# A change to a kernel

A Trainium2 kernel in raw Bass. Each change is traced through the code before it is run; then its result is given, and at the end why.

## The inputs

From the reference program:

~~~python
D_MODEL = 1024
BATCH = 1
SEQ = 512
DEPTH = 1
GRID_W = 64
CTX_LEN = 256
D_MIX = D_MODEL
RET_DIM = 64
RET_WIDTH = D_MIX // 2
RET_HEADS = RET_WIDTH // RET_DIM
RWKV_DIM = 64
RWKV_WIDTH = D_MIX - RET_WIDTH
RWKV_HEADS = RWKV_WIDTH // RWKV_DIM
DECAY_LORA = 64
ICLR_LORA = 64
GATE_LORA = 128
CHUNK = 128
CONV_W = 3
N_EXPERTS = 16
EC_CAPACITY = 2
D_EXPERT = D_MODEL
ROPE_BASE = 10000.0
NORM_EPS = 1e-6
RWKV_GN_EPS = 64e-5
RET_COLS = 5 * RET_WIDTH
RWKV_SPLITS = (RWKV_WIDTH, RWKV_WIDTH, RWKV_WIDTH, DECAY_LORA, DECAY_LORA, ICLR_LORA, GATE_LORA, GATE_LORA)
RWKV_COLS = sum(RWKV_SPLITS)
D_IN = RET_COLS + RWKV_COLS
DEPTH_2 = 2
N_MIXERS = 3
HEAD_DIM = 64
EPS = 1e-6
NEG_INF = -1e30
A_HEADS = D_MODEL // HEAD_DIM
A_WINDOWS = (128, 512, 2048)
A_DILATIONS = (1, 4, 16)
A_GROUPS = len(A_WINDOWS)
ROPE_THETA = 500000.0
ROPE_DIMS = HEAD_DIM // 4
B_CONV_WIDTH = 3
C_Q_HEADS = D_MODEL // HEAD_DIM
C_KV_HEADS = 4
C_THETA = 10000.0
Q_BLOCK = 128
D_FF = 4 * D_MODEL
def setup_inputs(seed=0):
    out = dict(first_inputs(seed))
    for name, value in second_inputs(seed + 1).items():
        if name != "x":
            out[name + "_2"] = value
    return out
def setup_inputs(seed=0):
    import zlib
    import numpy as np
    out = dict(_drawn_inputs(seed))
    spreads = {}
    factors = {'rwkv_lnx_b': 8.0,
     'norm1_2': 2.787,
     'a_q_gain_2': 8.0,
     'a_k_gain_2': 8.0,
     'norm2_2': 3.792}
    for name, (base, spread) in spreads.items():
        noise = np.random.default_rng([zlib.crc32(name.encode()), seed]).standard_normal(out[name].shape)
        drawn = base * np.exp(spread * noise) if base else spread * noise
        out[name] = __import__('jax').numpy.asarray(drawn.astype(out[name].dtype))
    for name, factor in factors.items():
        out[name] = (out[name] * factor).astype(out[name].dtype)
    return out
~~~

## The kernel

This version passes the check below. Parts that the changes do not touch are left out, as marked.

~~~python
from contextlib import ExitStack
import numpy as np
import concourse.bass as bass
from concourse import mybir
F32 = mybir.dt.float32
F32R = mybir.dt.float32r
U32 = mybir.dt.uint32
ALU = mybir.AluOpType
ACT = mybir.ActivationFunctionType
AX = mybir.AxisListType.X
P = 128
D = 1024
KD = D // P
T = 512
TC = 256
TA = T + TC
NT = T // P
NTC = TC // P
HD = 64
CH = 64
# ... lines 21 to 29 left out
CAP = 2 * T // E_N
FF = 4 * D
GRID_W = 64
SLOTS = 5
PW = 256
ROWS = 2
WIDE = 512
HK = KD // 2
HALO = 64
# ... lines 39 to 41 left out
class Tally:
    def __init__(self, sem):
        self.sem, self.n = sem, 0
# ... lines 45 to 48 left out
    def mark(self, ins):
        self.n += 1
        ins.then_inc(self.sem, 1)
    def settle(self, eng):
        eng.wait_ge(self.sem, self.n)
class Stream:
    def __init__(self, nc, slots, lo, hi, full, used, hi_ready, lo_ready, formed):
        self.nc, self.slots, self.lo, self.hi = nc, slots, lo, hi
        self.full, self.used, self.hi_ready, self.lo_ready, self.formed = full, used, hi_ready, lo_ready, formed
        self.panels, self.landed, self.shape, self.slot, self.before = [], [], [], [], []
        self.items, self.split = [], []
# ... lines 60 to 64 left out
    def add_slots(self, slots, full):
        first = len(self.items)
# ... lines 67 to 70 left out
        return len(self.slots)
    def add_single_slots(self, n, full):
        first = self.add_slots([None] * n, full) - n
        self.holder[first:] = [float("inf")] * n
        return list(range(first, first + n))
    def place(self, pieces, shape, n_slot, ends, slot=None):
        p = len(self.panels)
        s = min(range(n_slot), key=lambda i: self.holder[i]) if slot is None else slot
        self.slot.append(s)
        self.before.append(self.holder[s] if self.counts[s] else -1)
        if self.holder[s] != float("inf"):
            self.holder[s] = ends
        self.counts[s] += 16 * len(pieces)
        self.panels.append(pieces)
# ... lines 85 to 93 stand in the diff
            units = [(self.hi_at + i) % HI_UNITS for i in range(n)]
            self.hi_at = (self.hi_at + n) % HI_UNITS
            item.hi = units[0] * HI_UNIT
            item.hi_before = max(self.hi_holder[i] for i in units)
            for i in units:
                self.hi_holder[i] = len(self.items)
# ... lines 100 to 112 stand in the diff
    def add_matrix(self, w, rows, c0, c1, split=True, n_slot=SLOTS):
        for c in range(c0, c1, PW):
            self.add((w[rows:rows + D, c:min(c + PW, c1)], 0), split=split, n_slot=n_slot)
    def add_wide(self, w, rows, c0, c1):
        for c in range(c0, c1, WIDE):
            for r in range(rows, rows + D, D // 2):
                self.add((w[r:r + D // 2, c:c + WIDE], 0), row=WIDE)
    def add_seven(self, w, rows, turn):
        t = len(self.items)
        pair = [self.place(((w[rows:rows + D // 2, c:c + WIDE], 0),), (HK, WIDE, WIDE), SLOTS, end) for c, end in ((0, t + 1), (WIDE, t + 5))]
        part = lambda buf, c, r: self.view(buf(self.slot[pair[c]]), pair[c])[:, r::2]
        raw = lambda c, r: lambda: part(lambda s: self.slots[s], c, r)
        low = lambda c, r: lambda: part(lambda s: self.lo[:, s], c, r)
        own = lambda i: (lambda: self.own[:, i], lambda: self.own_lo[:, i])
# ... lines 127 to 151 stand in the diff
        V.tensor_tensor(t2, b22, t1, ALU.subtract).then_inc(self.formed, 1)
        dve.wait_ge(self.formed, group.n + 3)
        V.tensor_tensor(t4, b21, t2, ALU.subtract).then_inc(self.formed, 1)
    def view(self, buf, p, used=False):
        k, row, w = self.shape[p]
        v = buf[:, 0:k * row].rearrange("p (k n) -> p k n", k=k)
        return v[:, :, 0:w] if used else v
    def hi_view(self, item):
        k, row, w = item.shape
        return self.hi[:, item.hi:item.hi + k * row].rearrange("p (k n) -> p k n", k=k)
    def load_until(self, sp, n):
        while self.loaded < len(self.panels) and self.before[self.loaded] < n and self.slot[self.loaded] in self.open_slots:
# ... lines 164 to 166 left out
            for src, c in self.panels[p]:
                if c is None:
                    sp.dma_start(self.slots[s], src).then_inc(self.full[s], 16)
# ... lines 170 to 174 left out
    def round_next(self, act):
        item = self.items[self.split[self.rounded]]
        w = item.shape[2]
        if item.formed:
            act.wait_ge(self.formed, item.formed)
        else:
            act.wait_ge(self.full[self.slot[item.panel]], self.landed[item.panel])
        if item.hi_before >= 0:
            act.wait_ge(self.used, item.hi_before + 1)
        self.nc.scalar.copy(self.hi_view(item)[:, :, 0:w], item.raw()[:, :, 0:w]).then_inc(self.hi_ready, 1)
        self.rounded += 1
    def round_until(self, act, n):
        while self.rounded < len(self.split) and self.split[self.rounded] < n:
            self.round_next(act)
    def round_behind(self, act, n, stop):
        while self.rounded < len(self.split) and self.split[self.rounded] < stop and self.items[self.split[self.rounded]].hi_before < n:
            self.round_next(act)
    def reduce_until(self, pool, n):
        while self.reduced < len(self.split) and self.split[self.reduced] < n:
            q = self.reduced
            item = self.items[self.split[q]]
            w = item.shape[2]
# ... lines 197 to 204 stand in the diff
        pe.wait_ge(self.full[self.slot[item.panel]], self.landed[item.panel])
        self.taken += 1
        return item.raw()
    def take_split(self, pe):
        item = self.items[self.taken]
        pe.wait_ge(self.lo_ready, item.order + 1)
        self.taken += 1
        return self.hi_view(item), item.lo()
    def take_split_parts(self, pe):
        item = self.items[self.taken]
        self.taken += 1
        def part(b):
            pe.wait_ge((self.hi_ready, self.lo_ready)[b], item.order + 1)
            return item.lo() if b else self.hi_view(item)
# ... lines 219 to 227 left out
def dense_behind(nc, dst, left, right, ready, stop=KD):
# ... lines 229 to 242 left out
def consts():
# ... lines 244 to 248 left out
    row, column = i[:, None] % CH, i[None, 0:CH]
# ... lines 250 to 277 left out
    own = gamma[2 * np.arange(4)[None] + (i // HD)[:, None]]
# ... lines 279 to 321 left out
def front(nc, g, a, h_all):
    sem, st = g.sem, g.stream
# ... lines 324 to 340 left out
    step = Tally(sem("front_steps"))
    rows = param_rows(a)
    g.col = {}
    for n, group in enumerate(rows):
# ... lines 345 to 348 left out
    halves = (slice(0, 2), slice(64, 66))
    n_tile = NT + NTC
    with ExitStack() as tmp, nc.Block() as block:
        sb = lambda n, s: tmp.enter_context(nc.sbuf_tensor(n, s, F32))
        raw = sb("param_rows", [P, 3, P])
# ... lines 354 to 356 left out
        junk, warm = sb("pre_mix_sq", [P, 2, D]), sb("pre_mix_warm", [P, 1])
        xn = sb("pre_mix_xn", [P, n_tile, D])
# ... lines 359 to 371 left out
        def _(pool):
            nc.gpsimd.memset(raw[:], EPS).then_inc(padded, 1)
            nc.gpsimd.memset(g.ones[:], 1.0)
        @block.scalar
        def _(act):
            act.dma_start(g.ident[:], a["c_ident"]).then_inc(loaded[0], 16)
            act.wait_ge(padded, 1)
            for n, group in enumerate(rows):
                at = 0
                for name, k, src in group:
                    if name.endswith("_al"):
                        act.dma_start(raw[at:at + 1, n, 0:64], src.rearrange("(k n) -> k n", k=1)).then_inc(loaded[1], 16)
                    else:
                        act.dma_start(raw[at:at + k, n, :], src.rearrange("(k n) -> k n", n=P)).then_inc(loaded[min(n, 1)], 16)
# ... lines 386 to 393 left out
            for n, x in enumerate(tiles):
# ... lines 395 to 397 left out
                nc.scalar.activation(junk[:, n % 2, :], x, ACT.Square, accum_out=ms[:, n:n + 1]).then_inc(squares, 1)
# ... lines 399 to 403 left out
            for i in range(2 * KD):
# ... lines 405 to 408 left out
                nc.scalar.copy(h_all[:, i % KD, (lat, ctx)[i // KD]], acc[i % 3][:, 0:nt * P]).then_inc(kept_turned, 1)
        @block.tensor
        def _(pe):
            def turn(i):
# ... lines 413 to 421 left out
            nc.tensor.transpose(params[:, 0, :], raw[:, 0, :], g.ident[:]).then_inc(params_turned, 1)
            pe.wait_ge(silu_ready, 1)
            for n in range(n_panel):
# ... lines 425 to 427 left out
                mod_panel(nc, g, part[n % 2], w, halves).then_inc(st.used, 1)
# ... lines 429 to 443 left out
        def _(dve):
# ... lines 445 to 454 left out
            def normed(n):
                dve.wait_ge(rooted, n + 1)
                step.link(dve, V.reciprocal(rs[:, n:n + 1], rt[:, n:n + 1]))
                V.tensor_scalar(xn[:, n, :], tiles[n], rs[:, n:n + 1], None, ALU.mult).then_inc(scaled, 1)
# ... lines 459 to 477 left out
class FrontTail:
    def __init__(self, nc, g, h_all, h_hi, h_lo):
        self.nc, self.g, self.h_all, self.h_hi, self.h_lo = nc, g, h_all, h_hi, h_lo
        self.modulated = g.sem("pre_mix_modulated")
        self.rounded = g.sem("pre_mix_rounded")
# ... lines 483 to 489 left out
    def round(self, act, i):
        k, t, _ = self.tokens(i)
        act.wait_ge(self.modulated, i + 1)
        self.nc.scalar.copy(self.h_hi[:, k, t], self.h_all[:, k, t]).then_inc(self.rounded, 1)
    def reduce(self, dve, i):
        k, t, _ = self.tokens(i)
        dve.wait_ge(self.rounded, i + 1)
        self.nc.vector.tensor_tensor(self.h_lo[:, k, t], self.h_all[:, k, t], self.h_hi[:, k, t].bitcast(F32), ALU.subtract).then_inc(self.reduced, 1)
class TokenNorm:
    def __init__(self, nc, g, tmp, name, x, banks, gain, permuted, out=None, shift=None, hi=None, lo=None, xn=None, junk=None):
        sb = lambda n, s: tmp.enter_context(nc.sbuf_tensor(name + n, s, F32))
        self.nc, self.g, self.x, self.banks, self.gain, self.shift = nc, g, x, banks, gain, shift
        self.out, self.hi, self.lo = out, hi, lo
        self.order = "c (j p) -> c j p" if permuted else "c (p j) -> c j p"
        self.x_ready = g.sem(name + "_x_ready")
        self.squared = g.sem(name + "_squares")
# ... lines 506 to 508 left out
        self.rounded = g.sem(name + "_rounded")
        self.written = g.sem(name + "_written")
        self.odd_written = g.sem(name + "_odd_written") if hi is None else None
        self.step = Tally(g.sem(name + "_steps"))
        self.junk = sb("_sq", [P, 2, D]) if junk is None else junk
        self.xn = sb("_xn", [P, NT, 2, D // 2]) if xn is None else xn
        self.ms, self.rt, self.rs = (sb(n, [P, NT]) for n in ("_ms", "_rt", "_rs"))
    def square(self, act, j):
        act.wait_ge(self.x_ready, j + 1)
        if j >= 2:
            act.wait_ge(self.squared, j - 1)
        self.nc.scalar.activation(self.junk[:, j % 2], self.x[:, j], ACT.Square, accum_out=self.ms[:, j:j + 1]).then_inc(self.squared, 1)
# ... lines 521 to 523 left out
    def scale(self, dve, j):
# ... lines 525 to 527 left out
        halves = self.x[:, j].rearrange("p (c t) -> p c t", c=2)
        self.nc.vector.tensor_scalar(self.xn[:, j], halves, c, None, ALU.mult).then_inc(self.scaled, 1)
    def turn(self, pe, then=None, busy=(0, 0, 0)):
# ... lines 531 to 562 left out
    def lower(self, dve, k):
        src = self.banks[k % len(self.banks)]
        dve.wait_ge(self.rounded, k + 1)
        self.nc.vector.scalar_tensor_tensor(self.lo[:, k], src, self.gain(k), self.hi[:, k].bitcast(F32), ALU.mult, ALU.subtract).then_inc(self.written, 1)
# ... lines 567 to 575 left out
class PostNorm:
    def __init__(self, nc, g, tmp, name, col, y, row, banks):
        sb = lambda n, s: tmp.enter_context(nc.sbuf_tensor(name + n, s, F32))
        self.nc, self.g, self.col, self.y, self.row, self.banks = nc, g, col, y, row, banks
# ... lines 580 to 582 left out
        self.squared = g.sem(name + "_squares")
# ... lines 584 to 586 left out
        self.step = Tally(g.sem(name + "_steps"))
        self.diag = sb("_diag", [P, KD, P])
        self.junk = sb("_sq", [P, 2, 512])
# ... lines 590 to 609 left out
    def square(self, act, j, c, acc):
        n = self.ahead(j, c)
        if n >= 2:
            act.wait_ge(self.squared, n - 1)
        self.nc.scalar.activation(self.junk[:, n % 2], acc, ACT.Square, accum_out=self.ms[:, j, c:c + 1]).then_inc(self.squared, 1)
# ... lines 615 to 626 left out
    def add(self, dve, j, x, x_ready):
        c = self.rs[:, j:j + 1]
        dve.wait_ge(self.rooted, j + 1)
        self.step.link(dve, self.nc.vector.reciprocal(c, self.rt[:, j:j + 1]))
        dve.wait_ge(self.taken, self.ahead(j, 1) + 1)
        halves = x[:, j].rearrange("p (c t) -> p c t", c=2)
        self.nc.vector.scalar_tensor_tensor(halves, self.y[:, j], c, halves, ALU.mult, ALU.add).then_inc(x_ready, 1)
def retention_inputs(nc, g, tail, hT, q_tok, k_tok, v_tok, gates, rope, loads):
    sem, st = g.sem, g.stream
# ... lines 636 to 641 left out
    step = Tally(sem("ret_rope_steps"))
    with ExitStack() as tmp, nc.Block() as block:
# ... lines 644 to 654 left out
        def _(pe):
            def first(r):
# ... lines 657 to 743 left out
def retention_states(nc, g, q_tok, k_tok, v_tok, qT, kT, S, fade, hop):
    sem = g.sem
# ... lines 746 to 749 left out
    step = Tally(sem("ret_state_steps"))
    n_chunk = NTC + NT
    jobs = [(x, hp) for hp in range(4) for x in "qk"]
    with ExitStack() as tmp, nc.Block() as block:
# ... lines 754 to 757 left out
        def _(pe):
            def turn(n):
# ... lines 760 to 818 left out
def retention(nc, g, tmp, qT, kT, v_tok, gates, S, near, reach, latT):
    sem, p0 = g.sem, g.stream.taken
# ... lines 821 to 824 left out
    squared = sem("ret_squared")
# ... lines 826 to 830 left out
    step = Tally(sem("ret_norm_steps"))
# ... lines 832 to 842 left out
    by_half = lambda x: x.rearrange("p (b i t) -> p b i t", b=2, i=2)
# ... lines 844 to 906 left out
        V = nc.vector
# ... lines 908 to 962 left out
def conv(nc, dve, step, g, idx, out, parts, n=P):
    w = [x[0:n] for x in conv_taps(g, idx)]
    for src, t0, ln in parts:
        step.mark(nc.vector.tensor_scalar(out[0:n, t0:t0 + ln], src[0:n], w[1], None, ALU.mult))
    step.settle(dve)
    for src, t0, ln in parts:
# ... lines 969 to 971 left out
    for src, t0, ln in parts:
# ... lines 973 to 976 left out
    sem, st = g.sem, g.stream
    p0 = st.taken
    lat, ctx = slice(TC, TA), slice(0, TC)
    step = Tally(sem("rw_conv_steps"))
# ... lines 981 to 984 left out
    banks = [(5, 0, 1, 2), (3, 4, 5, 0), (1, 2, 3, 4), (5, 0, 1, 2)]
# ... lines 986 to 1102 left out
class RwkvPrep:
    def __init__(self, nc, g, hp, f, low, par, restart, temps, banks):
        nm = f"rw{hp}_"
        self.nc, self.g, self.hp, self.f, self.low, self.par, self.restart = nc, g, hp, f, low, par, restart
        self.banks = banks
# ... lines 1108 to 1121 left out
        self.step = Tally(g.sem(nm + "prep_steps"))
# ... lines 1123 to 1159 left out
        dst = (self.sg + (self.ic,))[i]
# ... lines 1161 to 1193 left out
        V = self.nc.vector
# ... lines 1195 to 1197 left out
        V = self.nc.vector
# ... lines 1199 to 1203 left out
        V, sg, (e0, e1, e2) = self.nc.vector, self.sg[d], self.ex[d]
# ... lines 1205 to 1215 left out
        V, f = self.nc.vector, self.f
# ... lines 1217 to 1221 left out
        V = self.nc.vector
# ... lines 1223 to 1230 left out
        V, f, (e0, e1, e2) = self.nc.vector, self.f, self.ex[d]
# ... lines 1232 to 1236 left out
    def carries(self, dve, d):
        V, f = self.nc.vector, self.f
        NB = TA // CH
        dve.wait_ge(self.exps_out, 4 * d + 1)
        self.step.link(dve, V.tensor_tensor(f.pe[:, d], f.pc[:, d], f.pn[:, d], ALU.mult))
        for s0, s1, n0 in ((0, NB - 1, 1),) if d == 0 else ((1, NBC, 0), (NBC + 1, NB, NBC), (0, 1, NB - 1)):
# ... lines 1243 to 1245 left out
class RwkvOut:
    def __init__(self, nc, g, hp, f, low, par, latT, banks):
        nm = f"rwo{hp}_"
        self.nc, self.g, self.hp, self.f, self.low, self.par, self.latT, self.banks = nc, g, hp, f, low, par, latT, banks
# ... lines 1250 to 1253 left out
        self.squared = g.sem(nm + "squared")
# ... lines 1255 to 1259 left out
        self.step = Tally(g.sem(nm + "steps"))
# ... lines 1261 to 1297 left out
    def finish(self, dve, i):
        V, step, d = self.nc.vector, self.step, i // 3
# ... lines 1300 to 1307 left out
        if i % 3 == 0:
            dve.wait_ge(self.rooted, d + 1)
            ins = V.scalar_tensor_tensor(y, y, self.col("lnx_w"), self.sq[:, d], ALU.mult, ALU.mult)
        elif i % 3 == 1:
            ins = V.scalar_tensor_tensor(y, y, self.col("lnx_b"), self.f.bonus, ALU.add, ALU.add)
        else:
            dve.wait_ge(self.gated, d + 1)
            ins = V.tensor_tensor(y, y, self.banks[2][d][:], ALU.mult)
# ... lines 1316 to 1318 left out
        nm = f"rwm{hp}_"
# ... lines 1320 to 1324 left out
        self.step = Tally(g.sem(nm + "steps"))
        self.halves = (slice(0, 2), slice(64, 66))
        self.part = part[0:98, 0:self.n_panel * HD].rearrange("r (n c) -> r n c", n=self.n_panel)
        self.turn = [b[:, 0:2 * self.n_panel].rearrange("p (n c) -> p n c", c=2) for b in banks]
# ... lines 1329 to 1349 left out
    def add(self, dve):
        V, g, hp, step = self.nc.vector, self.g, self.hp, self.step
        dve.wait_ge(self.turned, 1)
        c0 = (2 + hp) * KD
        for ins in mod_add(self.nc, g, c0, self.turn):
            step.mark(ins)
        step.settle(dve)
        gains = lambda i: g.cols[:, g.col["gains"] + i * KD:g.col["gains"] + (i + 1) * KD]
        if hp == 2:
            step.link(dve, V.tensor_scalar(g.ffn_scale[:], g.mod[:, c0:c0 + KD, :], 1.0, None, ALU.add))
            step.mark(V.tensor_tensor(g.ffn_scale[:], g.ffn_scale[:], gains(2).unsqueeze(2).to_broadcast([P, KD, 2]), ALU.mult))
        elif hp in (0, 3):
            step.mark(V.tensor_tensor(g.post[:, hp // 3], g.mod[:, c0:c0 + KD, 0], gains(1 + 2 * (hp // 3)), ALU.mult))
def rwkv_scan(nc, g, hp, f, tri, prep_of, out_of, spare, mixed):
    sem = g.sem
    nm = f"rws{hp}_"
    NB, NL = TA // CH, T // CH
# ... lines 1367 to 1375 left out
    step = Tally(sem(nm + "steps"))
# ... lines 1377 to 1382 left out
    with ExitStack() as tmp, nc.Block() as block:
# ... lines 1384 to 1400 left out
        both = [carve(2 * NB) for _ in range(2)]
# ... lines 1402 to 1405 left out
        T1, At, S = AK, AK, E1
        E = [E0, E1]
        bank = [tmp.enter_context(nc.psum_tensor(f"{nm}q{r}", [P, 2, T], F32)) for r in range(3)]
# ... lines 1409 to 1411 left out
        st, p0 = g.stream, g.stream.taken
# ... lines 1413 to 1426 left out
        own = lambda h, s: (h, s)
# ... lines 1428 to 1436 left out
        def four_tiles(lo=0, hi=NB):
# ... lines 1438 to 1448 left out
        def _(pe):
# ... lines 1450 to 1452 left out
            def crossing(d, name, outs, h, s, w=CH):
                row = outs(h, s)[0]
# ... lines 1455 to 1460 left out
            def half_product(name, d, x, xs, y, outs):
                for h, s in four_tiles(0, NB // 2):
                    row, i = xs(h, s + NB // 2 * int(name[1]))
# ... lines 1464 to 1647 left out
        def _(dve):
# ... lines 1649 to 1651 left out
            def run(name, d):
# ... lines 1653 to 1690 left out
                elif name[0] == "S":
                    n = int(name[1:])
                    s, s1 = order[d][n], order[d][n + 1]
# ... lines 1694 to 1726 left out
        def _(act):
# ... lines 1728 to 1747 left out
            for job in act_jobs[1:]:
# ... lines 1749 to 1758 left out
                elif mixed and job == "T2":
                    st.round_until(act, p0 + mods.n_panel + 1)
                    x, hi, lo = mixed
# ... lines 1762 to 1776 left out
        def _(pool):
# ... lines 1778 to 1788 left out
            if mixed:
                st.reduce_until(pool, p0 + mods.n_panel + 1)
                x, hi, lo = mixed
# ... lines 1792 to 1801 left out
    st = g.stream
# ... lines 1803 to 1836 left out
def project_rows(nc, g, name, part, x, norm_of, banks, begun=False, x_after=None, xn=None, junk=None):
    st = g.stream
    first = 1 if begun else 0
# ... lines 1840 to 1845 left out
        norm = norm_of(tmp, [b[:] for b in banks], xn=xn, junk=junk)
# ... lines 1847 to 1896 left out
def project_mixed(nc, g, name, xT, part, x, x_loads, loads, post_of, norm_of, acc, w_r, fold, rows_bank, logit):
    st = g.stream
# ... lines 1899 to 1901 left out
    rounded = g.sem(name + "_rounded")
# ... lines 1903 to 1905 left out
    with ExitStack() as tmp, nc.Block() as block:
        norm = norm_of(tmp, acc[0:4])
# ... lines 1908 to 1914 left out
        halves = [slice(0, T // 2), slice(T // 2, T)]
# ... lines 1916 to 2002 left out
def router(nc, g, h2T, bank, logits, spare, count_up, xq, raw, h2, sel, aff, aff_parts, late_slots):
    sem, st = g.sem, g.stream
# ... lines 2005 to 2021 left out
    step = Tally(sem("router_steps"))
    rounds = CAP // 8
    with ExitStack() as tmp, nc.Block() as block:
        sb = lambda n, s, dt=F32: tmp.enter_context(nc.sbuf_tensor("router_" + n, s, dt))
# ... lines 2026 to 2145 left out
    for first, units in ((0, (("down", 2), ("gate", 4))), (2, (("gate", 5), ("up", 5))), (4, (("gate", 7), ("up", 7)))):
# ... lines 2147 to 2152 left out
def experts(nc, g, xq, xn, ye, selT, h2, sel, aff_parts, gu, hid, aff_col, spare_slots):
    sem, st = g.sem, g.stream
# ... lines 2155 to 2160 left out
    hidden = sem("moe_hidden_ready")
    rounded = sem("moe_down_rounded")
# ... lines 2163 to 2170 left out
    with ExitStack() as tmp, nc.Block() as block:
        acc = {kind: [tmp.enter_context(nc.psum_tensor(f"moe_{kind}{h}", [P, 512], F32)) for h in range(2)] for kind in ("gate", "up")}
        turn = [tmp.enter_context(nc.psum_tensor(f"moe_t{i}", [P, 512], F32)) for i in range(2)]
# ... lines 2174 to 2186 left out
        def _(pe):
            last_turned, u = -1, 0
            def early(t, i):
                nonlocal u
                for kind, n in steps[t][i]:
# ... lines 2192 to 2196 left out
                    if kind in ("second", "half"):
                        slots = slice(4 * CAP, 8 * CAP) if kind == "second" else slice(8 * CAP, 16 * CAP)
# ... lines 2199 to 2288 left out
        def _(dve):
            V = nc.vector
            def hide(q):
# ... lines 2292 to 2296 left out
            def keep(t):
                u = int(counts[t])
                for kind, n in [x for chunk in steps[t] for x in chunk]:
# ... lines 2300 to 2321 left out
                    else:
                        dve.wait_ge(step_kept, u - 7)
                        ins = V.tensor_tensor(xn[:, n], xn[:, n], bank, ALU.add)
# ... lines 2325 to 2347 left out
    st = g.stream
# ... lines 2349 to 2351 left out
        norm = norm_of(tmp, [b[:] for b in banks])
# ... lines 2353 to 2406 left out
PER_GROUP = 6 * NT
# ... lines 2408 to 2419 left out
def dilated(nc, g, f, groups, acc, spill, tables, restore, moves, num, md, o_tok, o_hi, o_lo, others, ahead):
    sem, st = g.sem, g.stream
# ... lines 2422 to 2444 left out
    step = Tally(sem("a_steps"))
# ... lines 2446 to 2456 left out
    with ExitStack() as tmp, nc.Block() as block:
# ... lines 2458 to 2486 left out
        def _(pe):
# ... lines 2488 to 2534 left out
            def score(u):
# ... lines 2536 to 2541 left out
                for i, j in enumerate(tiles(u)):
                    first = j * P if near else HALO + j * P
                    if not near:
                        pieces = [(j, j + 1)]
                    else:
                        pieces = [(j - 1, j + 1)] if j else [(NT - 1, NT), (0, 1)]
# ... lines 2548 to 2555 left out
            def turn(u, e):
# ... lines 2557 to 2628 left out
        def _(act):
            def empty(m):
# ... lines 2631 to 2645 left out
                if part % 3 < 2:
# ... lines 2647 to 2652 left out
                    nc.scalar.activation(groups[n].sq[:, j], flat(acc[j][:]), ACT.Square).then_inc(sq_written, 1)
                nc.scalar.copy((f.q, f.k, groups[n].v)[part % 3][:, j, :], flat(acc[j][:])).then_inc(emptied, 1)
# ... lines 2655 to 2657 left out
            def write_q(n, hp):
# ... lines 2659 to 2661 left out
                nc.scalar.copy(f.qT[:, hp, HALO:HALO + T], flat(tp[:])).then_inc(q_written, 1)
# ... lines 2663 to 2670 left out
            def copy(u, e):
                n = 2 * u + e
                act.wait_ge(turned, n + 1)
                if n >= 2:
                    act.wait_ge(applied, n - 1)
                nc.scalar.copy(f.pT[e][:], tp[:]).then_inc(copied, 1)
# ... lines 2677 to 2679 left out
            def round_out(half, c):
                act.wait_ge(o_turned, 4 * half + c + 1)
                nc.scalar.copy(o_hi[half][:, c], flat((sc[c % 2] if half else tp)[:])).then_inc(o_rounded, 1)
# ... lines 2683 to 2722 left out
        def _(dve):
# ... lines 2724 to 2727 left out
            def maxima(u, e):
# ... lines 2729 to 2739 left out
                V.tensor_reduce(groups[n].md[:, js[0]:js[-1] + 1, 0, h], x, AX, ALU.max, negate=True).then_inc(maxed, 1)
            by_pair = lambda x: x.rearrange("p j e d -> p e j d")
            def keep(n, hp):
                dve.wait_ge(applied, 2 * (group_units[n][(hp + 1) * len(group_units[n]) // 4 - 1] + 1))
                V.tensor_copy(by_pair(groups[n].num[:, :, 2 * hp:2 * hp + 2, :]), pv[:]).then_inc(kept, 1)
# ... lines 2745 to 2774 left out
            def rotate(i, h=slice(0, GH)):
# ... lines 2776 to 2785 left out
                V.tensor_tensor(x1, prod[0], prod[1], ALU.subtract).then_inc(normed, 1)
                V.tensor_tensor(x2, prod[2], prod[3], ALU.add).then_inc(normed, 1)
                dve.wait_ge(normed, 2 * (i + 1) + (2 if h.start else 0))
            def first_shift():
# ... lines 2790 to 2794 left out
                V.tensor_tensor(wt[:], every(top[:], 3), low, ALU.subtract).then_inc(shifted, 1)
# ... lines 2796 to 2809 left out
            def pair_shift():
# ... lines 2811 to 2814 left out
                V.tensor_tensor(wt[:, 0:2], every(top[:], 2), low[:, 0:2], ALU.subtract).then_inc(shifted, 1)
# ... lines 2816 to 2825 left out
            def last_shift(i):
# ... lines 2827 to 2830 left out
                V.tensor_tensor(wd[:, 1, :, h], wt[:, 0, :, h], low[:, 2, :, h], ALU.subtract).then_inc(shifted, 1)
# ... lines 2832 to 2851 left out
            def reduce_out(half, c):
                dve.wait_ge(o_rounded, 4 * half + c + 1)
                V.tensor_tensor(o_lo[half][:, c], flat((sc[c % 2] if half else tp)[:]), o_hi[half][:, c].bitcast(F32),
                                ALU.subtract).then_inc(o_lowered, 1)
# ... lines 2856 to 2914 left out
def norm_slots(i):
    first = PER_GROUP * (i // 2) + 8 * (i % 2 + 1)
    return (first, first + 1, first + 2) if i == 2 * N_GROUP - 1 else (first, first + 2, first + 4)
N_UP = FF // PW
N_DOWN = N_UP // 2
SEVEN = ((0, 0, 0, 0), (1, 1, 0, 0), (4, 0, 0, 1), (3, 1, 1, 1), (5, 0, 1, 1), (6, 1, 0, 1), (2, 0, 1, 0))
FRESH = (0, 1, 3)
def mlp_order():
    order = [("up", 0), ("up", 1)]
    for n in range(N_DOWN):
        order += [("up", u) for u in (2 * n + 2, 2 * n + 3) if u < N_UP] + [("down", n)]
    return order
def mlp(nc, g, nm, yT, x, banks, ahead, groups, norm_of=None, store=None):
    sem, st = g.sem, g.stream
    p0 = st.taken
    order = mlp_order()
    at = [p0 + int(n) for n in np.cumsum([0] + [1 if kind == "up" else len(SEVEN) for kind, _ in order])]
    stop = at[-1] + (1 if norm_of else 0)
# ... lines 2933 to 2954 stand in the diff
            st.load_until(sp, at[-1])
            if store:
                for j in range(NT):
                    sp.wait_ge(added, j + 1)
                    sp.dma_start(store[1][:, j], x[:, j]).then_inc(store[0], 16)
                sp.wait_ge(store[0], 16 * NT)
        @block.tensor
        def _(pe):
            for kind, n in order:
# ... lines 2964 to 2970 stand in the diff
                            dense_behind(nc, up[0][0][:], left, right, lambda k: ahead.ready(pe, k))
                        else:
                            last = dense(nc, up[n % 2][h][:], left, right)
                    last.then_inc(st.used, 1)
                    continue
                pe.wait_ge(hidden, 2 * n + 2)
                for i, (block_of, chain, _, _) in enumerate(SEVEN):
                    w = st.take_split(pe)
                    for s in range(2):
                        if i >= 2:
                            pe.wait_ge(drained, 14 * n + 2 * (i - 2) + s + 1)
                        elif n:
                            pe.wait_ge(drained, 14 * (n - 1) + 2 * (6, 5)[i] + s + 1)
                        for a, b in ((0, 0), (0, 1), (1, 0)):
                            for k in range(2):
                                last = nc.tensor.matmul(acc[chain][s][:], hid_parts[a][:, (2 * n + k) % 4, block_of, s * P:(s + 1) * P], w[b][:, k, :],
# ... lines 2987 to 3020 stand in the diff
                    if j:
                        norm.root(act, j - 1)
                norm.root(act, NT - 1)
                for k in range(LEAD):
                    norm.round(act, k)
        @block.vector
        def _(dve):
# ... lines 3028 to 3048 stand in the diff
                    dve.wait_ge(st.used, at[t] + i + 1)
                else:
                    dve.wait_ge(filled, 7 * n + i + 1)
                before = max([j for j in range(i) if SEVEN[j][2:] == (row, c)], default=-1)
                if before >= 0:
                    dve.wait_ge(drained, 14 * n + 2 * before + s + 1)
                elif n:
                    dve.wait_ge(drained, 14 * (n - 1) + 2 * max(j for j in range(7) if SEVEN[j][2:] == (row, c)) + s + 1)
                d = x[:, 2 * row + s, c * WIDE:(c + 1) * WIDE]
                last = V.tensor_tensor(d, d, acc[chain][s][:], ALU.add)
                if n + 1 < N_DOWN or i < 5:
                    last.then_inc(drained, 1)
                else:
                    last.then_inc(norm.x_ready if norm else added, 1)
            for k in range(LEAD, KD):
# ... lines 3064 to 3086 stand in the diff
                for k in range(LEAD):
                    norm.lower(dve, k)
    return norm
def gated_conv(nc, g, yT, z_hi, z_lo, banks, ahead, x, norm_of):
    sem, st = g.sem, g.stream
    p0 = st.taken
    emptied = sem("gc_emptied")
    copied = sem("gc_b_c_copied")
    rounded = sem("gc_rounded")
    step = Tally(sem("gc_steps"))
# ... lines 3097 to 3099 left out
    n_chunk, n_panel = D // PW, 2 * D // WIDE
    p1 = p0 + 3 * n_chunk
    with ExitStack() as tmp, nc.Block() as block:
# ... lines 3103 to 3107 left out
        norm = norm_of(tmp, [b[:] for b in banks])
# ... lines 3109 to 3149 left out
        def _(act):
            def split(c):
                act.wait_ge(emptied, c + 1)
                nc.scalar.copy(z_hi[:, 2 * c:2 * c + 2], z[:, c % 2]).then_inc(rounded, 1)
# ... lines 3154 to 3178 left out
        def _(dve):
# ... lines 3180 to 3183 left out
            def lower(c):
                dve.wait_ge(rounded, c + 1)
                V.tensor_tensor(z_lo[:, 2 * c:2 * c + 2], z[:, c % 2], z_hi[:, 2 * c:2 * c + 2].bitcast(F32), ALU.subtract).then_inc(lowered, 1)
# ... lines 3187 to 3228 left out
def program(nc, a, out):
    with ExitStack() as ctx:
        g = Buffers()
        g.sb = lambda n, s, dt=F32: ctx.enter_context(nc.sbuf_tensor(n, s, dt))
        g.sb_in = lambda stack, n, s, dt=F32: stack.enter_context(nc.sbuf_tensor(n, s, dt))
        g.passing = []
        def sem(name):
            g.passing.append(nc.alloc_semaphore(name=name))
            return g.passing[-1]
# ... lines 3238 to 3241 left out
        def twin(name, shape, dtype, side="left"):
            size = 4 * int(np.prod(shape[1:]))
            return nc.alloc_sbuf_tensor_at(name, shape, dtype, offset=nc.sbuf_base - size if side == "left" else nc.sbuf_top)
        g.twin = twin
        g.sem = sem
# ... lines 3247 to 3290 left out
        for kind, q in expert_order():
            if (kind, q) == ("down", 2):
                spare_slots = set(range(st.add_slots([None] * 2, more(2)) - 2, len(st.slots)))
            for i in range(N_CHUNK):
                for e in (2 * q, 2 * q + 1):
                    p = len(st.panels) - first_expert
                    st.add_rows(expert_weights[kind][e], i, slot=homes.get(p), n_slot=SLOTS if p < 15 else None)
        for half in range(2):
            for grp in range(3):
                for part in range(3):
                    c0 = (grp * 3 + part) * D + half * 512
                    st.add_wide(a["a_wqkv"], 0, c0, c0 + WIDE)
        st.add_wide(a["a_wo"], 0, 0, D)
        def add_mlp(layer):
# ... lines 3305 to 3311 stand in the diff
        mlp_groups = [add_mlp(0)]
        for c in range(0, D, PW):
            for part in range(3):
                st.add((a["b_win"][:, part * D + c:part * D + c + PW], 0))
        add_rows_first(a["b_wout"])
        mlp_groups.append(add_mlp(1))
        with ExitStack() as first:
            latT = g.sb_in(first, "latT", [P, KD, T])
            lat_lo = g.twin("latT_lo", [P, KD, T], F32R)
            with ExitStack() as mix:
                mix.enter_context(nc.sbuf_tensor("hT_margin", [P, 56], F32, side="right"))
                h_all = mix.enter_context(nc.sbuf_tensor("hT", [P, KD, TA], F32, side="right"))
                h_lo = g.twin("hT_lo", [P, KD, TA], F32R, "right")
                h_hi = mix.enter_context(nc.sbuf_tensor("hT_hi", [P, KD, TA], F32R, side="right"))
# ... lines 3326 to 3406 left out
            halves = lambda x: [x[:, 4 * i:4 * i + 4, :].rearrange("p k t -> p (k t)") for i in range(2)]
            by_token = lambda x: x.rearrange("(p j) d -> p j d", j=NT)
            late = ctx.enter_context(ExitStack())
            with ExitStack() as moe:
# ... lines 3411 to 3413 left out
                xn = xs[:].rearrange("p (n t) -> p n t", t=WIDE)
# ... lines 3415 to 3422 left out
                with ExitStack() as tmp:
# ... lines 3424 to 3428 left out
                    with ExitStack() as head:
                        w_r = head.enter_context(nc.sbuf_tensor("w_router", [P, KD, 32], F32))
                        mix = xn[:, 0:2 * NT].rearrange("p (j c) t -> p j c t", c=2)
                        row = g.sb_in(head, "post_mix_row", [P, D])
# ... lines 3433 to 3445 left out
                    hid = g.sb_in(work, "moe_hid", [P, 2, KD, P])
# ... lines 3447 to 3458 left out
                row = g.sb_in(moe, "post_ffn_row", [P, D])
# ... lines 3460 to 3470 left out
            with ExitStack() as att:
# ... lines 3472 to 3503 left out
                groups = [Buffers() for _ in range(6)]
# ... lines 3505 to 3514 left out
                ahead = project_rows(nc, g, "a_wo", lambda i, k: (o_hi, o_lo)[i][k // 4][:, k % 4], x, normed("norm2_0", "norm2", 0, True), banks, True,
                             x_after=(x_restored, 16),
                             xn=flat[:, 0:NT * D].rearrange("p (j c d) -> p j c d", j=NT, c=2), junk=flat[:, NT * D:6 * D].rearrange("p (j d) -> p j d", j=2))
# ... lines 3518 to 3536 left out
    for name, shape in _FLAT.items():
# ... lines 3538 to 3550 left out
~~~

## The check

Each version is built for the chip and then run in the instruction-level simulator with its race detector on. The run must end, and the outputs must be finite and agree with the reference within bounds. A version can fail by a data race, a semaphore race, a deadlock, NaN or inf, wrong values, a read of memory that it has not written, or a refusal by the build. The simulator fills memory that was never written with NaN and refuses most reads of bytes that still belong to an earlier tile. The race detector takes semaphore waits and drains, with what follows from them, as order. Queue order serves between TensorE's matmuls and transposes, except in the row-tile case below; on another engine it does not order a compute instruction's write after an earlier compute instruction's read, whatever the distance. It also counts as data races, when nothing orders them, two engines on one PSUM bank and 32-partition quadrant, reads included; two matmuls from different row tiles of one tiling mode into one bank and quadrant; and two Pool instructions in which different Q7 cores both read or both write the same 16 partitions, the cores being counted from each operand's start partition. A wait on an engine's compute instruction covers its earlier compute instructions. Most reads of SBUF or PSUM bytes last written under another tensor's name are refused, padding included.

## Change 1, to the kernel above

~~~diff
--- before.py
+++ after.py
@@ -85,9 +85,9 @@
         self.landed.append(self.counts[s])
         self.shape.append(shape)
         return p
-    def add_item(self, split, shape, raw, lo, panel=None, formed=0, settled=0):
+    def add_item(self, split, shape, raw, lo, panel=None, formed=0, settled=0, halves=False):
         item = Buffers()
-        item.shape, item.raw, item.lo, item.panel, item.formed, item.settled = shape, raw, lo, panel, formed, settled
+        item.shape, item.raw, item.lo, item.panel, item.formed, item.settled, item.halves = shape, raw, lo, panel, formed, settled, halves
         if split:
             n = -(-shape[0] * shape[1] // HI_UNIT)
             self.hi_at += -self.hi_at % n
@@ -100,13 +100,13 @@
             item.order = len(self.split)
             self.split.append(len(self.items))
         self.items.append(item)
-    def one_item(self, p, split):
+    def one_item(self, p, split, halves=False):
         s = self.slot[p]
         lo = (lambda: self.view(self.lo[:, s], p)) if split else None
-        self.add_item(split, self.shape[p], lambda: self.view(self.slots[s], p), lo, panel=p)
-    def add(self, *pieces, split=True, row=PW, n_slot=SLOTS):
+        self.add_item(split, self.shape[p], lambda: self.view(self.slots[s], p), lo, panel=p, halves=halves)
+    def add(self, *pieces, split=True, row=PW, n_slot=SLOTS, halves=False):
         shape = (pieces[0][0].shape[0] // P, row, sum(src.shape[1] for src, _ in pieces))
-        self.one_item(self.place(pieces, shape, n_slot, len(self.items)), split)
+        self.one_item(self.place(pieces, shape, n_slot, len(self.items)), split, halves)
     def add_rows(self, w, i, slot=None, n_slot=None):
         src = w.rearrange("(p k) n -> p (k n)", p=P)[:, i * ROWS * D:(i + 1) * ROWS * D]
         self.one_item(self.place(((src, None),), (ROWS, D, D), n_slot or len(self.slots), len(self.items), slot), False)
@@ -127,25 +127,23 @@
         shape = (HK // 2, WIDE, WIDE)
         group = Buffers()
         group.pair, group.first, group.n = pair, t, self.n_formed
-        group.b, group.t = [[raw(c, r) for c in range(2)] for r in range(2)], [own(i)[0] for i in (0, 1, 2 + turn)]
+        group.b, group.t = [[raw(c, r) for c in range(2)] for r in range(2)], [own(3 * turn + i)[0] for i in range(3)]
         t1, t3, t2, t4 = range(group.n + 1, group.n + 5)
         self.n_formed = t4
         self.add_item(True, shape, raw(0, 0), low(0, 0), panel=pair[0], settled=t1)
         self.add_item(True, shape, raw(0, 1), low(0, 1), panel=pair[0], settled=t4)
-        self.add_item(True, shape, *own(1), formed=t2, settled=t4)
-        self.add_item(True, shape, *own(0), formed=t1, settled=t2)
+        self.add_item(True, shape, *own(3 * turn + 1), formed=t2, settled=t4)
+        self.add_item(True, shape, *own(3 * turn), formed=t1, settled=t2)
         self.add_item(True, shape, raw(1, 0), low(1, 0), formed=t3, settled=t3)
         self.add_item(True, shape, raw(1, 1), low(1, 1), panel=pair[1], settled=t2)
-        self.add_item(True, shape, *own(2 + turn), formed=t4, settled=t4)
+        self.add_item(True, shape, *own(3 * turn + 2), formed=t4, settled=t4)
         return group
-    def form_seven(self, dve, group, behind):
+    def form_seven(self, dve, group):
         V = self.nc.vector
         (b11, b12), (b21, b22) = ([x() for x in r] for r in group.b)
         t1, t2, t4 = (x() for x in group.t)
         for p in group.pair:
             dve.wait_ge(self.full[self.slot[p]], self.landed[p])
-        if behind is not None:
-            dve.wait_ge(self.used, behind.first + 4)
         V.tensor_tensor(t1, b12, b11, ALU.subtract).then_inc(self.formed, 1)
         V.tensor_tensor(b12, b22, b12, ALU.subtract).then_inc(self.formed, 1)
         dve.wait_ge(self.formed, group.n + 1)
@@ -197,8 +195,12 @@
             if item.settled:
                 pool.wait_ge(self.formed, item.settled)
             pool.wait_ge(self.hi_ready, q + 1)
-            self.nc.gpsimd.tensor_tensor(item.lo()[:, :, 0:w], item.raw()[:, :, 0:w],
-                                         self.hi_view(item)[:, :, 0:w].bitcast(F32), ALU.subtract).then_inc(self.lo_ready, 1)
+            n_part = 2 if item.halves else 1
+            for i in range(n_part):
+                k = slice(i * item.shape[0] // n_part, (i + 1) * item.shape[0] // n_part)
+                last = self.nc.gpsimd.tensor_tensor(item.lo()[:, k, 0:w], item.raw()[:, k, 0:w],
+                                                    self.hi_view(item)[:, k, 0:w].bitcast(F32), ALU.subtract)
+            last.then_inc(self.lo_ready, 1)
             self.reduced += 1
     def take(self, pe):
         item = self.items[self.taken]
@@ -2933,22 +2935,26 @@
     positive = sem(nm + "_relu_ready")
     squared = sem(nm + "_squared")
     combined = sem(nm + "_hidden_combined")
-    rounded = sem(nm + "_rounded")
+    own_rounded, sums_rounded = sem(nm + "_own_rounded"), sem(nm + "_sums_rounded")
+    up_free = sem(nm + "_up_free")
     hidden = sem(nm + "_hidden_ready")
     filled = sem(nm + "_filled")
     drained = sem(nm + "_drained")
     step = Tally(sem(nm + "_steps"))
     with ExitStack() as tmp, nc.Block() as block:
-        hid = tmp.enter_context(nc.sbuf_tensor(nm + "_hid", [P, 4, 7, T // 2], F32))
-        hid_lo = g.twin(nm + "_hid_lo", [P, 4, 7, T // 2], F32R)
+        slots = lambda x: x[:, WIDE:].rearrange("p (u b t) -> p u b t", u=4, b=7)
+        hid_row = tmp.enter_context(nc.sbuf_tensor(nm + "_hid", [P, WIDE + 14 * T], F32))
+        hid_lo = slots(g.twin(nm + "_hid_lo", [P, WIDE + 14 * T], F32R))
+        hid = slots(hid_row)
         hid_hi = tmp.enter_context(nc.sbuf_tensor(nm + "_hid_hi", [P, 4, 7, T // 2], F32R))
-        own = tmp.enter_context(nc.sbuf_tensor(nm + "_own", [P, 4, HK // 2, WIDE], F32))
-        st.own, st.own_lo = own, g.twin(nm + "_own_lo", [P, 4, HK // 2, WIDE], F32R)
-        hid_parts = (hid_hi[:], hid_lo[:])
+        own = tmp.enter_context(nc.sbuf_tensor(nm + "_own", [P, 6, HK // 2, WIDE], F32))
+        st.own, st.own_lo = own, g.twin(nm + "_own_lo", [P, 6, HK // 2, WIDE], F32R)
+        hid_parts = (hid_hi[:], hid_lo)
         up, acc = [banks[0:2], banks[2:4]], [banks[4:6], banks[6:8]]
-        by_half = lambda u, h: hid[:, u % 4, 0:6:5] if h == 0 else hid[:, u % 4, 1:3]
+        hidden_at = lambda n: [n] if n < 2 else [n - 1, n] if n % 2 == 0 and n > 2 else [n] if n == 2 else []
         from_up = lambda u, h: up[u % 2][h][:].rearrange("p (i t) -> p i t", i=2)
-        norm = norm_of(tmp, [b[:] for b in banks]) if norm_of else None
+        norm = norm_of(tmp, [b[:] for b in banks], xn=hid_row[:, 0:NT * D].rearrange("p (j c d) -> p j c d", j=NT, c=2),
+                       junk=own[:, 0:2].rearrange("p i k n -> p i (k n)")) if norm_of else None
         added = sem(nm + "_tiles_added")
         @block.sync
         def _(sp):
@@ -2964,7 +2970,7 @@
                 if kind == "up":
                     w = st.take_split(pe)
                     if n >= 2:
-                        pe.wait_ge(squared, n - 1)
+                        pe.wait_ge(up_free, n - 1)
                     for h in range(2):
                         left, right = lambda a, k: w[a][:, k, h * P:(h + 1) * P], lambda b, k: yT[b][:, k, :]
                         if n + h == 0:
@@ -2987,34 +2993,41 @@
                                                         start=(i in FRESH and a + b + k == 0), stop=(a + k == 2), skip_group_check=i not in FRESH)
                         last.then_inc(st.used if s else filled, 1)
             if norm:
-                pe.wait_ge(squared, N_UP)
+                pe.wait_ge(up_free, N_UP)
                 norm.turn(pe, busy=(0, 9, 0))
         @block.gpsimd
         def _(pool):
             st.reduce_until(pool, stop)
         @block.scalar
         def _(act):
-            def round_hidden(u):
+            def relu(u):
+                for h in range(2):
+                    last = nc.scalar.activation(hid[:, u % 4, 2 * h:2 * h + 2], from_up(u, h), ACT.Relu)
+                last.then_inc(positive, 1)
+            def round_own(u):
                 act.wait_ge(combined, u + 1)
-                nc.scalar.copy(hid_hi[:, u % 4], hid[:, u % 4]).then_inc(rounded, 1)
+                nc.scalar.copy(hid_hi[:, u % 4, 0], from_up(u, 0)[:, 0])
+                nc.scalar.copy(hid_hi[:, u % 4, 1:3], from_up(u, 1)).then_inc(own_rounded, 1)
+            def round_sums(u):
+                nc.scalar.copy(hid_hi[:, u % 4, 3:7], hid[:, u % 4, 3:7]).then_inc(sums_rounded, 1)
             for k in range(LEAD, KD):
                 ahead.round(act, k)
             st.round_until(act, p0 + 2)
             for t, (kind, n) in enumerate(order):
                 if kind == "up":
                     act.wait_ge(st.used, at[t] + 1)
-                    for h in range(2):
-                        last = nc.scalar.activation(by_half(n, h), from_up(n, h), ACT.Relu)
-                    last.then_inc(positive, 1)
+                    relu(n)
                     st.round_behind(act, at[t] + 1, stop)
-                    if n % 2 == 0 or n == 1:
-                        round_hidden(n)
+                    for u in hidden_at(n):
+                        round_own(u)
+                        round_sums(u)
                     continue
                 for i in range(len(SEVEN)):
                     act.wait_ge(st.used, at[t] + i + 1)
                     st.round_behind(act, at[t] + i + 1, stop)
-                    if i == 1 and 2 * n + 3 < N_UP:
-                        round_hidden(2 * n + 3)
+                    if n + 2 == N_DOWN and i == 0:
+                        round_own(N_UP - 1)
+                        round_sums(N_UP - 1)
             if norm:
                 for j in range(NT):
                     norm.square(act, j)
@@ -3028,21 +3041,26 @@
             V = nc.vector
             def square(u):
                 dve.wait_ge(positive, u + 1)
-                for h in range(2):
-                    last = V.tensor_tensor(by_half(u, h), by_half(u, h), from_up(u, h), ALU.mult)
+                for src, i, dst in ((from_up(u, 0)[:, 0], 0, from_up(u, 0)[:, 0]), (from_up(u, 0)[:, 1], 1, hid[:, u % 4, 5]),
+                                    (from_up(u, 1), slice(2, 4), from_up(u, 1))):
+                    last = V.tensor_tensor(dst, hid[:, u % 4, i], src, ALU.mult)
                 last.then_inc(squared, 1)
             def combine(u):
-                a11, a12, a22, s1, s2, a21, s4 = (hid[:, u % 4, i] for i in range(7))
+                s1, s2, s3, s4 = (hid[:, u % 4, i] for i in (3, 4, 5, 6))
+                a11, a12, a21, a22 = from_up(u, 0)[:, 0], from_up(u, 1)[:, 0], s3, from_up(u, 1)[:, 1]
                 dve.wait_ge(squared, u + 1)
                 step.mark(V.tensor_tensor(s1, a21, a22, ALU.add))
                 first = step.n
-                step.mark(V.tensor_tensor(a21, a11, a21, ALU.subtract))
+                step.mark(V.tensor_tensor(s3, a11, a21, ALU.subtract))
                 dve.wait_ge(step.sem, first)
                 step.link(dve, V.tensor_tensor(s2, s1, a11, ALU.subtract))
                 V.tensor_tensor(s4, a12, s2, ALU.subtract).then_inc(combined, 1)
             def lower(u):
-                dve.wait_ge(rounded, u + 1)
-                V.tensor_tensor(hid_parts[1][:, u % 4], hid[:, u % 4], hid_hi[:, u % 4].bitcast(F32), ALU.subtract).then_inc(hidden, 1)
+                dve.wait_ge(own_rounded, u + 1)
+                V.tensor_tensor(hid_parts[1][:, u % 4, 0], from_up(u, 0)[:, 0], hid_hi[:, u % 4, 0].bitcast(F32), ALU.subtract)
+                V.tensor_tensor(hid_parts[1][:, u % 4, 1:3], from_up(u, 1), hid_hi[:, u % 4, 1:3].bitcast(F32), ALU.subtract).then_inc(up_free, 1)
+                dve.wait_ge(sums_rounded, u + 1)
+                V.tensor_tensor(hid_parts[1][:, u % 4, 3:7], hid[:, u % 4, 3:7], hid_hi[:, u % 4, 3:7].bitcast(F32), ALU.subtract).then_inc(hidden, 1)
             def drain(n, t, i, s):
                 _, chain, row, c = SEVEN[i]
                 if s:
@@ -3064,23 +3082,27 @@
                 ahead.lower(dve, k)
             for t, (kind, n) in enumerate(order):
                 if kind == "up":
-                    if n % 2 == 0 and 0 < n:
-                        st.form_seven(dve, groups[n // 2 - 1], groups[n // 2 - 2] if n > 2 else None)
-                    if n % 2 == 0 or n == 1:
-                        square(n)
-                        combine(n)
-                        lower(n)
+                    hide = hidden_at(n)
+                    for u in hide:
+                        square(u)
+                        combine(u)
+                        if u == n and n % 2 == 0 and n:
+                            st.form_seven(dve, groups[n // 2 - 1])
+                        lower(u)
                     continue
-                u = 2 * n + 3
                 for i in range(len(SEVEN)):
-                    if u < N_UP and i < 3:
-                        (square, combine, lower)[i](u)
                     for s in range(2):
                         drain(n, t, i, s)
                         if norm and n + 1 == N_DOWN and i == 6:
                             norm.scale(dve, s)
-                    if n + 2 == N_DOWN and i == 3:
-                        st.form_seven(dve, groups[n + 1], groups[n])
+                    if n + 2 == N_DOWN:
+                        if i == 0:
+                            square(N_UP - 1)
+                            combine(N_UP - 1)
+                        elif i == 1:
+                            lower(N_UP - 1)
+                        elif i == 2:
+                            st.form_seven(dve, groups[n + 1])
             if norm:
                 norm.scale(dve, 2)
                 norm.scale(dve, 3)
@@ -3305,7 +3327,7 @@
             groups = []
             for kind, n in mlp_order():
                 if kind == "up":
-                    st.add((a["mlp_w1"][layer][:, n * PW:(n + 1) * PW], 0))
+                    st.add((a["mlp_w1"][layer][:, n * PW:(n + 1) * PW], 0), halves=True)
                 else:
                     groups.append(st.add_seven(a["mlp_w2"][layer], n * D // 2, n % 2))
             return groups
~~~

### Trace

1. The hunks in order.
- `add_item`, `one_item`, `add`: a `halves` flag.
- `add_seven`: `own` indices become `3 * turn + i`.
- `form_seven`: the wait on `used` goes.
- `reduce_until`: two Pool instructions for `halves` items, one `lo_ready` increment.
- `mlp` head: new `own_rounded`, `sums_rounded`, `up_free`; `hid` starts 512 elements into `hid_row`; `own` has 6 entries; `xn` lies in `hid_row`, `junk` in `own`.
- TensorE: two waits move from `squared` to `up_free`.
- ScalarE: `relu`, `round_own` (reads the `up` banks), `round_sums`, scheduled by `hidden_at`.
- VectorE: `square` writes PSUM in place; `combine` and `lower` read it.
- VectorE schedule: `form_seven` moves behind `combine(n)`.
- `add_mlp`: up panels get `halves=True`.

2. Values. The old `by_half` put up0[0], up0[1] in blocks 0, 5 and up1[0], up1[1] in blocks 1, 2. Now `relu` fills blocks 0:2 and 2:4. `square` leaves a11 in up0[0], a21 in block 5, and a12, a22 in up1. `round_own` and `lower` put up0[0] in block 0 and up1 in blocks 1:3. Blocks 3 to 6 are s1, s2, s3, s4 as before. The mapping agrees with `SEVEN`.

3. Operands. The Trainium skill, page "PSUM — Partial Sum Buffer", allows a VectorE instruction one PSUM tensor input and only 4-byte writes. Each instruction of `square`, `combine` and `lower` has at most one `from_up` input (a21 is `s3`, in SBUF). The in-place writes are fp32. Pool touches only SBUF.

4. Coverage. `N_UP` = 16, `N_DOWN` = 8. The order is up0..up3, down0, up4, up5, down1, ..., up14, up15, down6, down7. `hidden_at` gives 0:[0], 1:[1], 2:[2], 4:[3,4], ..., 14:[13,14]; u = 15 is handled in down6. Every new semaphore has one incrementing engine, counts u+1 in rising order and ends at 16, matching `pe.wait_ge(up_free, N_UP)` and `hidden` ≥ 16 for down7.

5. PSUM banks. Can two engines meet on `up[u % 2]`? The chain is: matmuls → `used` → `relu` → `positive` → `square`, `combine` → `combined` → `round_own` → `own_rounded` (on the second copy, covering the first) → `lower` → `up_free` → matmuls of up u+2. At n = 4, `relu(4)` reads banks 0, 1 while `square(3)` works in banks 2, 3. Between `combine` and `lower` VectorE runs only `form_seven` (SBUF) or drains (banks 4 to 7). No overlap is left.

6. `hid` slots. `relu(4)` writes slot 0, whose bytes down0 read as `hid_lo`. It waits `used` ≥ at[up4]+1, and up4 follows down0 on TensorE. `relu(15)` (slot 3) follows down5 the same way. `s1` overwrites block 3 behind `dve.wait_ge(squared, u + 1)`. `round_sums` stands behind the `combined` wait of `round_own`, and `lower` overwrites 3:7 only after `sums_rounded`. The pair s1 (reads block 5), s3 (writes block 5) has no wait between; it is the old pair with the same block-5 accesses, so the diff adds no access there. Names: `relu`, `square` and `combine` rewrite every block under `_hid` before it is read as `hid`; `lower` writes all seven under `_hid_lo`.

7. The removed wait. `form_seven(groups[m])` writes `own[3 * (m % 2)..]`, last read in down m−2. For m = 2 it runs at up6, after the drains of down1, whose last waits `used` ≥ at+7. For m = 7 it runs in down6 at i = 2, after the drains of down5. TensorE took those items behind `lo_ready`, so the ScalarE and Pool accesses are covered too.

8. `xn` and `junk`. A slot is 7 × 256 = 1792 elements: slot 0 is 512:2304, slot 1 is 2304:4096. `xn` is 0:4096, so it ends where slot 2 starts. down7 reads slots (14+k) % 4 = 2, 3. `norm.scale` follows drains that waited for down7, so down6's reads of slots 0, 1 are complete; `scale` writes all four tiles under `_hid`. `junk` is `own[0:2]`, group 6, [P, 2, 1024], only written, after ScalarE's waits on `used` in down7.

9. Pool halves. k = 0:4 and 4:8 are disjoint, all operands start at partition 0, so each core keeps its own 16 partitions. The increment on the second covers the first.

10. Plain waits. up5 needs `up_free` ≥ 4, that is `lower(3)`, which needs `round_own(3)`, which needs only up4 and `combine(3)`. down1 needs `hidden` ≥ 4, the same `lower(3)`. down7 needs `lower(15)` at i = 1 of down6; `round_own(15)` is issued at i = 0. With five slots, group 7's panels replace group 5's second panel and up14, both free before down6.

11. Can `round_behind` block ScalarE before `round_own`? At up4 ScalarE runs `relu(4)`, `round_behind(at[t] + 1)`, then `round_own(3)`. VectorE runs `lower(3)`, which waits `own_rounded` ≥ 4, before `form_seven(groups[1])`. If `round_behind` reaches item 2 of down1 (`formed=t2`), both stop for ever. It reaches it when that item's `hi_before` ≤ at[up4]. An up item is 2048 elements, a seven item 1024. Counting in units of 1024:
- 4 units: down0 takes 0,1,2,3,0,1,2; up4 aligns to 0,1; up5 takes 2,3; items 0, 1 of down1 take 0, 1; item 2 takes unit 2, held by up5. Not reached; no cycle.
- 6 units: up4 takes 4,5; up5 0,1; items 0, 1 take 2, 3; item 2 takes unit 4, held by up4. Reached; a cycle.
- 8 units: the old code would already block at up1, so this is excluded.
`HI_UNIT` and `HI_UNITS` are left out. The printed `st.round_until(act, p0 + 2)` rounds two up panels ahead, which fits both remaining cases and settles neither.

12. Space. `hid_row` grows 2 KiB and `own` 8 KiB per partition; with a norm 24 KiB of `_xn` and `_sq` are saved. The total cannot be formed from the printed lines.

13. Weighing. No printed line yields a certain fault. The one open risk is the cycle of step 11, which exists only for a ring of six units and rests on constants left out; it would be a deadlock. The riskiest new access is the reuse of the `up` banks as storage through `lower`, closed by the chain of step 5, `pe.wait_ge(up_free, n - 1)` and `dve.wait_ge(own_rounded, u + 1)` included. The forecast is a pass, with deadlock as the likeliest alternative.

Verdict before the run: it passes the check (chance of passing: 57 in 100).

### Result

The version passed the check. It also gave the right result on a Trainium2 chip.

## Why change 1 passed

A near version failed with a data race:

~~~text
PsumBankConflict: PSUM bank conflict (core 0): Activation READ(late0) and the earlier DVE READ(late0) both use PSUM bank 0, partitions 0-31, and nothing orders them: the earlier instruction is DVE instruction #1307 and engine Activation is only synchronized with DVE instructions through #1305.
Prior Instruction I-22314 : DVE TensorTensor out=[dt.float32@mlp0_hid_set+1792:[[7680, 128], [1, 256]]] in=[dt.float32@late0_set:[[512, 128], [1, 256]], dt.float32@mlp0_hid_set+1792:[[7680, 128], [1, 256]]] op=AluOpType.subtract  update:S[mlp0_steps]++1
[cut]
~~~

From that version to this one:

~~~diff
--- before.py
+++ after.py
@@ -3006,9 +3006,8 @@
                 last.then_inc(positive, 1)
             def round_own(u):
-                act.wait_ge(squared, u + 1)
+                act.wait_ge(combined, u + 1)
                 nc.scalar.copy(hid_hi[:, u % 4, 0], from_up(u, 0)[:, 0])
                 nc.scalar.copy(hid_hi[:, u % 4, 1:3], from_up(u, 1)).then_inc(own_rounded, 1)
             def round_sums(u):
-                act.wait_ge(combined, u + 1)
                 nc.scalar.copy(hid_hi[:, u % 4, 3:7], hid[:, u % 4, 3:7]).then_inc(sums_rounded, 1)
             for k in range(LEAD, KD):
~~~

The change keeps a11, a12 and a22 in the `up` PSUM banks after the matmuls, so ScalarE and VectorE now both read them. The deciding rule comes from the stated check and from the Trainium skill, page "PSUM — Partial Sum Buffer": two engines on one bank and 32-partition quadrant collide, read against read included. Message and page agree.

The line that holds it is `act.wait_ge(combined, u + 1)` at the head of `round_own`. `combined` is incremented by the last instruction of `combine`, so ScalarE's copies from `from_up(u, 0)` start only after all of `combine`'s PSUM reads. `dve.wait_ge(own_rounded, u + 1)` then keeps `lower` behind those copies.

The near version waited on `squared` there, which covers only `square`. The message's prior instruction I-22314 writes and reads `mlp0_hid_set+1792` with row 7680 = 512 + 14 × 512. Offset 1792 = 512 + 5 × 256 is block 5 of slot 0, so it is `V.tensor_tensor(s3, a11, a21, ALU.subtract)`, reading a11 from bank 0. ScalarE was synchronized through #1305, two instructions before #1307, which fits the last instruction of `square`. The ScalarE instruction is cut; it is likely the copy of `from_up(u, 0)[:, 0]`. On a chip such a pair raises a collision error by that page if the two accesses overlap in time; no chip run of the near version is shown.

The trace in hindsight. The forecast was right. Step 5 decided it: its chain `combine` → `combined` → `round_own` → `own_rounded` → `lower` → `up_free` contains the wait that the near version lacked.

Step 11 rested on left-out lines (`HI_UNIT`, `HI_UNITS`) and on guessed ring sizes and starting positions. The run ended, so the cycle between `round_behind` and `form_seven` does not occur in this version. Step 10's slot replacement rested on `SLOTS = 5` and a partly printed `load_until`; the finished run settles it. Step 12's open space total is settled by the build accepting the kernel.

To carry over. When a change keeps intermediate values in a PSUM bank that ScalarE and VectorE both read, check that, each time the bank passes from one engine to the other, the first access there is ordered, by waits or drains and what follows from them, behind the other engine's last access before it to the same bank and 32-partition quadrant, reads included, and not merely behind the producer of the data.
